# A change to a kernel

A Trainium2 kernel in raw Bass. Each change is traced through the code before it is run; then its result is given, and at the end why.

## The inputs

From the reference program:

~~~python
D_MODEL = 1024
BATCH = 1
SEQ = 128
DEPTH = 2
DEC_BATCH = 1
DEC_SEQ = 256
PAST_LEN = 128
GRID_W = 64
HEAD_DIM = 64
FOURIER_CH = D_MODEL // 4
FOURIER_GROUPS = 4
FOURIER_GW = FOURIER_CH // FOURIER_GROUPS
NA_DIM = D_MODEL - FOURIER_CH
NA_HEADS = NA_DIM // HEAD_DIM
NA_MAX_ROWS = 8
NA_COLS = 16
EVEN_IN = FOURIER_CH + 3 * NA_DIM
POOL_WINDOWS = (2, 4, 8, 16)
POOL_CH = D_MODEL // 4
POOL_GW = POOL_CH // len(POOL_WINDOWS)
RWKV_DIM = D_MODEL - POOL_CH
RWKV_HEADS = RWKV_DIM // HEAD_DIM
DECAY_LORA = 64
ICLR_LORA = 64
GATE_LORA = 128
RWKV_IN = 3 * RWKV_DIM + 2 * DECAY_LORA + 2 * ICLR_LORA + GATE_LORA
ODD_IN = POOL_CH + RWKV_IN
RW_SPLITS = (RWKV_DIM, 2 * RWKV_DIM, 3 * RWKV_DIM, 3 * RWKV_DIM + DECAY_LORA, 3 * RWKV_DIM + 2 * DECAY_LORA,
             3 * RWKV_DIM + 2 * DECAY_LORA + ICLR_LORA, 3 * RWKV_DIM + 2 * DECAY_LORA + 2 * ICLR_LORA)
D_FF = 2816
N_EXPERTS = 8
TOP_K = 2
D_FF_EXPERT = 1408
N_EVEN = (DEPTH + 1) // 2
N_ODD = DEPTH // 2
~~~

The reference program's inputs, by name, type and shape:

~~~text
x_prompt: float32 [1, 128, 1024]
x_sample: float32 [1, 256, 1024]
cache_na_k: float32 [1, 1, 128, 12, 64]
cache_na_v: float32 [1, 1, 128, 12, 64]
state_wkv: float32 [1, 1, 2, 12, 64, 64]
c: float32 [1, 1024]
c_ctx: float32 [1024]
mod_w: float32 [2, 1024, 6144]
mod_b: float32 [2, 6144]
norm_mix: float32 [2, 1024]
norm_ffn: float32 [2, 1024]
norm_final: float32 [1024]
na_w_in: float32 [1, 1024, 2560]
fourier_w: float32 [1, 4, 64, 64]
na_rel_bias: float32 [1, 12, 15, 31]
na_w_out: float32 [1, 1024, 1024]
ffn_w_gate: float32 [1, 1024, 2816]
ffn_w_up: float32 [1, 1024, 2816]
ffn_w_down: float32 [1, 2816, 1024]
rw_w_in: float32 [1, 1024, 2944]
pool_w: float32 [1, 4, 64, 64]
pool_scale: float32 [1, 256]
shift_mu: float32 [1, 2, 2688]
decay_w0: float32 [1, 2, 768]
decay_up: float32 [1, 2, 64, 768]
iclr_a0: float32 [1, 2, 768]
iclr_up: float32 [1, 2, 64, 768]
gate_up: float32 [1, 128, 768]
k_k: float32 [1, 768]
k_a: float32 [1, 768]
r_k: float32 [1, 12, 64]
gn_w: float32 [1, 768]
gn_b: float32 [1, 768]
rw_w_out: float32 [1, 1024, 1024]
router_w: float32 [1, 1024, 8]
router_b: float32 [1, 8]
moe_w_gate: float32 [1, 8, 1024, 1408]
moe_w_up: float32 [1, 8, 1024, 1408]
moe_w_down: float32 [1, 8, 1408, 1024]
~~~

## The kernel

This version passes the check below. Parts that the changes do not touch are left out, as marked.

~~~python
import math
from contextlib import ExitStack
import concourse.bass as bass
from concourse import mybir
F32 = mybir.dt.float32
F32R = mybir.dt.float32r
I32 = mybir.dt.int32
ALU = mybir.AluOpType
ACT = mybir.ActivationFunctionType
AX = mybir.AxisListType
P = 128
D = 1024
KT = D // P
SEQ, DEC = 128, 256
TOK = SEQ + DEC
TT = TOK // P
BANK = 512
HD = 64
PAIRS = 6
GRID_W, ROWS, WIN = 64, 4, 16
BIAS_ROW, BIAS_HEAD = 31, 15 * 31
FF = 2816
FFE = 1408
NE = 8
C = 64
NCH = TOK // C
RMS_EPS, GN_EPS, L2_EPS = 1e-6, 64e-5, 1e-12
DECAY = math.exp(-0.5)
LEVELS = (2, 4, 8, 16, 32)
MAX_ITEMS = 13
ITEM_COLS = 16
POOL_WINDOWS = (2, 4, 8, 16)
CONSTS = {}
# ... lines 34 to 39 left out
N_CONSTS = _at
def steps(names):
    names = list(names)
    place = {name: i for i, name in enumerate(names)}
    assert len(place) == len(names)
    given = []
    def inc(name):
        assert place[name] == len(given) % len(names), name
        given.append(name)
        return 1
    def at(name, j=0):
        return j * len(names) + place[name] + 1
    return inc, at
class Core:
    def __init__(self, nc, I, O):
        self.nc, self.I, self.O = nc, I, O
def build(nc, I, O):
    with ExitStack() as whole:
        R = Core(nc, I, O)
        R.sem = lambda name: whole.enter_context(nc.semaphore(name))
        R.passed = R.sem("wait_passed")
        R.sb = lambda name, shape, dt=F32: whole.enter_context(nc.sbuf_tensor(name, shape, dt))
        R.PS = whole.enter_context(nc.psum_tensor("banks", [P, 8, BANK], F32))
        R.B = [R.PS[:, i, :] for i in range(8)]
        R.X = R.sb("residual", [P, TT, D])
        R.HT = R.sb("normed_by_channel", [P, KT, TOK])
        R.ident = R.sb("identity", [P, P])
        R.spot = R.sb("spot", [P, 8])
        R.scale_col = R.sb("scale_columns", [P, 4, KT, 2])
        R.shift_col = R.sb("shift_columns", [P, 4, KT, 2])
        R.VT = R.sb("parameter_columns", [P, 50])
        R.ffn_gate = R.sb("ffn_gate_rows", [P, 2, D])
        R.cond = R.sb("silu_cond", [P, KT, 32])
        R.bias_rows = nc.dram_tensor("bias_rows", [P, 12 * 2 * ROWS * GRID_W], F32).ap()
        R.bias_spread = R.sem("bias_spread")
        R.x_loaded, R.mod_small = R.sem("x_loaded"), R.sem("mod_small_loaded")
        R.mod_loaded = [R.sem(f"mod_w_loaded{s}") for s in range(10)]
# ... lines 77 to 83 left out
def local(R):
    stack = ExitStack()
    return stack, lambda name, shape, dt=F32: stack.enter_context(R.nc.sbuf_tensor(name, shape, dt))
def tables_for(R, function, place):
    R.nc.scalar.activation(R.spot[:, place:place + 1], R.spot[:, 0:1], function)
def const(R, name):
    a, b = CONSTS[name]
    return R.I["consts"][:, a:b]
# ... lines 92 to 114 left out
            def _(dve):
                nc.vector.memset(R.spot[:, :], 1.0)
                nc.vector.memset(R.cond[:, :, :], 0.0).then_inc(cleared, 1)
            @block.tensor
            def _(pe):
                pe.wait_ge(load_rows, 7 * 16)
                pe.wait_ge(load_const, 16)
                nc.tensor.transpose(R.B[0][:, 0:50], rows[:, :], R.ident[0:50, 0:50]).then_inc(turned, 1)
            @block.scalar
            def _(act):
                act.wait_ge(turned, 1)
                nc.scalar.activation(R.VT[:, :], R.B[0][:, 0:50], ACT.Copy).then_inc(copied, 1)
                act.wait_ge(cleared, 1)
                nc.scalar.activation(R.cond[:, :, 0], R.B[0][:, 0:8], ACT.Silu)
                nc.scalar.activation(R.cond[:, :, 1], R.B[0][:, 8:16], ACT.Silu)
def modulation_buffers(R, sb):
    R.mod_w = sb("mod_w_slots", [P, len(R.mod_loaded), 2048])
    R.mod_bias, R.mod_pick = sb("mod_bias_row", [1, 3, 2048]), sb("pick", [P, 2, P])
def modulation_rows(R, sp):
    sp.dma_start(R.mod_bias[0:1, :, :], R.I["mod_b"][0:1, :].rearrange("a (g n) -> a g n", g=3)).then_inc(R.mod_small, 16)
    sp.dma_start(R.mod_pick[:, :, :], const(R, "pick").rearrange("p (c n) -> p c n", c=2)).then_inc(R.mod_small, 16)
def modulation_loads(R, sp, chunks):
    for u in chunks:
        g, k = divmod(u, KT)
        s = u % len(R.mod_loaded)
        sp.dma_start(R.mod_w[:, s, :], R.I["mod_w"][0, k * P:(k + 1) * P, g * 2048:(g + 1) * 2048]).then_inc(R.mod_loaded[s], 16)
def modulation(R, ahead):
    nc = R.nc
    stack, sb = local(R)
    with stack:
        W = R.mod_w
        bias, pick, small = R.mod_bias, R.mod_pick, R.mod_small
        one = sb("mod_one", [1, 32])
        M = sb("mod_rows", [P, 3, BANK])
# ... lines 149 to 161 left out
            def _(sp):
                for u in range(SLOTS, 3 * KT):
                    sp.wait_ge(used, u - SLOTS + 1)
                    modulation_loads(R, sp, [u])
                ahead(sp)
                sp.wait_ge(R.x_loaded, 32)
# ... lines 168 to 232 left out
def second_modulation(R):
    nc = R.nc
    stack, sb = local(R)
    with stack:
# ... lines 237 to 240 left out
        A = R.mod_sums
# ... lines 242 to 260 left out
            def _(act):
                for i in range(0, 8, 2):
                    _, c, to, h = gates[i]
                    act.wait_ge(pe_done, pe_at(f"gate{i}"))
                    nc.scalar.activation(to[:, c, h * BANK:(h + 1) * BANK], R.B[i][:, :], ACT.Copy)
# ... lines 266 to 279 left out
def normed(R, n, ahead=None):
    nc = R.nc
    stack, sb = local(R)
    with stack:
        XN = sb(f"scaled{n}", [P, TT, D])
# ... lines 285 to 293 left out
                def _(sp):
                    ahead(sp)
# ... lines 296 to 311 left out
            def _(dve):
                dve.wait_ge(act_done, act_at("squares"))
                nc.vector.tensor_scalar(ms[:, :], ss[:, :], 1.0 / D, RMS_EPS, ALU.mult, ALU.add).then_inc(dve_done, dve_inc("mean"))
                dve.wait_ge(act_done, act_at("root"))
                nc.vector.reciprocal(rs[:, :], rt[:, :]).then_inc(dve_done, dve_inc("rstd"))
                dve.wait_ge(dve_done, dve_at("rstd"))
                nc.vector.tensor_scalar(XN[:, 1, :], R.X[:, 1, :], rs[:, 1:2], None, ALU.mult).then_inc(dve_done, dve_inc("scaled1"))
                for k in range(1, KT, 2):
                    dve.wait_ge(turned, k + 1)
                    for c, cols in ((0, slice(0, SEQ)), (1, slice(SEQ, TOK))):
                        nc.vector.tensor_scalar(R.HT[:, k, cols], R.B[k][:, cols], R.scale_col[:, n, k, c:c + 1],
                                                R.shift_col[:, n, k, c:c + 1], ALU.mult, ALU.add)
            @block.tensor
            def _(pe):
                pe.wait_ge(act_done, act_at("scaled2"))
                pe.wait_ge(dve_done, dve_at("scaled1"))
                for k in range(KT):
                    for t in range(TT):
                        mm = nc.tensor.transpose(R.B[k][:, t * P:(t + 1) * P], XN[:, t, k * P:(k + 1) * P], R.ident[:, :])
                    mm.then_inc(turned, 1)
def layer0(R):
    whole, sb = local(R)
# ... lines 334 to 351 left out
                    def first_pair(sp):
                        for m in range(3):
                            qkv_load(R, sp, m, 0)
                        ctx_k_load(R, sp, 0)
                        ctx_v_load(R, sp, 0)
                    fourier(R, ahead=first_pair)
                    attention(R, ahead=lambda sp: mixed_loads(R, sp, R.I["na_w_out"][0]))
                    def first_tiles(sp):
                        for p in range(2):
                            dense_loads(R, sp, p, p * P)
# ... lines 362 to 369 left out
def fourier_buffers(R, sb):
    R.f_w = sb("fourier_w_in", [P, KT, 256])
    R.f_tables = sb("dft_channels", [P, 256]), sb("dft_latent", [P, 4, DEC]), sb("dft_prompt", [P, 2, SEQ])
    R.f_w_in, R.f_tables_in = R.sem("fw_in"), R.sem("fw_tables")
def fourier_loads(R, sp):
    dc, ds, dp = R.f_tables
    sp.dma_start(R.f_w[:, :, :], R.I["na_w_in"][0].rearrange("(k p) n -> p k n", p=P)[:, :, 0:256]).then_inc(R.f_w_in, 16)
    sp.dma_start(dc[:, :], const(R, "dft_c")).then_inc(R.f_tables_in, 16)
    sp.dma_start(ds[:, :, :], const(R, "dft_s").rearrange("p (a n) -> p a n", a=4)).then_inc(R.f_tables_in, 16)
    sp.dma_start(dp[:, :, :], const(R, "dft_p").rearrange("p (a n) -> p a n", a=2)).then_inc(R.f_tables_in, 16)
def fourier(R, ahead):
    nc = R.nc
    stack, sb = local(R)
    with stack:
        W, (dc, ds, dp) = R.f_w, R.f_tables
        GW = sb("group_w", [P, 2, P])
        fT = sb("fourier_in", [P, 2, TOK])
        XCS = sb("channel_dft", [P, TT, 2, 256])
# ... lines 388 to 395 left out
            def _(dve):
                nc.vector.memset(GW[:, :, :], 0.0).then_inc(zero, 1)
            @block.sync
            def _(sp):
                sp.wait_ge(zero, 1)
                for g in range(4):
                    sp.dma_start(GW[64 * (g % 2):64 * (g % 2) + 64, g // 2, 64 * (g % 2):64 * (g % 2) + 64],
                                 R.I["fourier_w"][0, g]).then_inc(gw, 16)
                ahead(sp)
            @block.gpsimd
            def _(pool):
                rows_of = R.bias_rows.rearrange("(a c) (h t r k) -> a t h c r k", a=2, h=12, t=2, r=ROWS)
                for i in range(ROWS):
                    for r in range(ROWS):
                        src = bass.AP(R.I["na_rel_bias"].tensor, (7 - i + r) * BIAS_ROW + 15,
                                      [[BIAS_HEAD, 12], [-1, GRID_W], [1, GRID_W]])
                        pool.dma_start(rows_of[i % 2, i // 2, :, :, r, :], src).then_inc(R.bias_spread, 16)
# ... lines 413 to 456 left out
def attention_buffers(R, sb):
    R.qkv_w, R.ctx_k, R.ctx_v = sb("qkv_w", [P, 3, KT, P]), sb("ck", [P, P]), sb("cv", [P, P])
    R.qkv_in = [R.sem(f"{m}_w_loaded") for m in "qkv"]
    R.ctx_k_in, R.ctx_v_in = R.sem("ctx_k_loaded"), R.sem("ctx_v_loaded")
def qkv_load(R, sp, m, c):
    w_in = R.I["na_w_in"][0].rearrange("(k p) n -> p k n", p=P)
    sp.dma_start(R.qkv_w[:, m, :, :], w_in[:, :, 256 + 768 * m:1024 + 768 * m][:, :, bass.ds(c, P)]).then_inc(R.qkv_in[m], 16)
def ctx_k_load(R, sp, c):
    sp.dma_start(R.ctx_k[:, :], R.I["cache_na_k"][0, 0].rearrange("n h d -> n (h d)")[:, bass.ds(c, P)]).then_inc(R.ctx_k_in, 16)
def ctx_v_load(R, sp, c):
    sp.dma_start(R.ctx_v[:, :], R.I["cache_na_v"][0, 0].rearrange("n h d -> n (h d)")[:, bass.ds(c, P)]).then_inc(R.ctx_v_in, 16)
def attention(R, ahead):
    nc = R.nc
    stack, sb = local(R)
    with stack:
        W, ck, cv = R.qkv_w, R.ctx_k, R.ctx_v
        qT, kT = sb("qT", [P, TOK]), sb("kT", [P, TOK])
        V = sb("v", [P, TT, P])
# ... lines 475 to 477 left out
        S = sb("scores", [P, 2, TOK])
        Pn = sb("probs", [P, 2, TOK])
        PT = sb("probs_T", [P, 2, TOK])
# ... lines 481 to 495 left out
        def bias_loads(sp, j):
            sp.dma_start(bias[:, :, :, :], R.bias_rows.rearrange("p (j n) -> p j n", j=PAIRS)[:, bass.ds(j, 1), :]
                         .rearrange("p a (h t n) -> p (a h) t n", h=2, t=2)).then_inc(b_loaded, 16)
# ... lines 499 to 528 left out
            def _(pool):
                with pool.Fori(0, PAIRS) as j:
                    pool.wait_ge(dve_done, dve_at("kp", j))
                    pool.dma_start(nk[:, bass.ds(j * P, P)], kp[:, :]).then_inc(stored, 16)
                    pool.dma_start(nv[:, bass.ds(j * P, P)], V[:, 0, :]).then_inc(stored, 16)
                pool.wait_ge(stored, 32 * PAIRS)
# ... lines 535 to 557 left out
                    def scores(u):
                        h, t = units[u]
                        rows = slice(64 * h, 64 * h + 64)
                        if u >= 2:
                            pe.wait_ge(dve_done, dve_at(f"s{u - 2}", j))
                        if t == 0:
                            mm = nc.tensor.matmul(R.B[u % 2][:, 0:SEQ], qT[rows, 0:SEQ], kT[rows, 0:SEQ], start=True, stop=True)
                        else:
                            q = qT[rows, t * P:(t + 1) * P]
                            nc.tensor.matmul(R.B[u % 2][:, 0:DEC], q, kT[rows, SEQ:TOK], start=True, stop=True)
                            mm = nc.tensor.matmul(R.B[u % 2][:, DEC:TOK], q, ckT[rows, :], start=True, stop=True)
                        mm.then_inc(pe_done, pe_inc(f"s{u}"))
# ... lines 570 to 649 left out
                    def weighed(u):
                        n = SEQ if units[u][1] == 0 else TOK
                        dve.wait_ge(act_done, act_at(f"exp{u}", j))
                        nc.vector.reciprocal(inv[:, u:u + 1], tot[:, u:u + 1]).then_inc(dve_done, dve_inc(f"inv{u}"))
                        dve.wait_ge(dve_done, dve_at(f"inv{u}", j))
                        nc.vector.tensor_scalar(Pn[:, u % 2, 0:n], Pn[:, u % 2, 0:n], inv[:, u:u + 1], None, ALU.mult).then_inc(dve_done, dve_inc(f"p{u}"))
# ... lines 656 to 660 left out
def mixed_buffers(R, sb, l):
    R.w_out, R.w_out_in = sb(f"w_out{l}", [P, KT, D]), [R.sem(f"w_out{l}_{q}") for q in range(4)]
def mixed_loads(R, sp, w_out):
    for q in range(4):
        sp.dma_start(R.w_out[:, 2 * q:2 * q + 2, :], w_out[2 * q * P:(2 * q + 2) * P, :].rearrange("(k p) n -> p k n", p=P))\
            .then_inc(R.w_out_in[q], 16)
def mixed(R, l, ahead):
    nc = R.nc
    stack, sb = local(R)
    with stack:
        W, loaded = R.w_out, R.w_out_in
        Y = sb(f"gated{l}", [P, 6, BANK])
# ... lines 673 to 675 left out
            def _(sp):
                ahead(sp)
            @block.tensor
            def _(pe):
                for t in range(TT):
                    for h in range(2):
                        for k in range(KT):
                            if t == 0 and h == 0 and k % 2 == 0:
                                pe.wait_ge(loaded[k // 2], 16)
                            mm = nc.tensor.matmul(R.B[2 * t + h][:, :], R.MT[:, k, t * P:(t + 1) * P], W[:, k, h * BANK:(h + 1) * BANK],
                                                  start=(k == 0), stop=(k == KT - 1))
                        mm.then_inc(done, 1)
            @block.scalar
            def _(act):
                tables_for(R, ACT.Sqrt, 1)
            @block.vector
            def _(dve):
                for u in range(6):
                    t, h = divmod(u, 2)
                    dve.wait_ge(done, u + 1)
                    nc.vector.tensor_tensor(Y[:, u, :], R.B[u][:, :], R.mix_gate[:, min(t, 1), h * BANK:(h + 1) * BANK], ALU.mult)\
                        .then_inc(gated, 1)
            @block.gpsimd
            def _(pool):
                for u in range(6):
                    t, h = divmod(u, 2)
                    x = R.X[:, t, h * BANK:(h + 1) * BANK]
                    pool.wait_ge(gated, u + 1)
                    nc.gpsimd.tensor_tensor(x, x, Y[:, u, :], ALU.add)
def dense_buffers(R, sb):
    R.gu_w, R.gu_in = sb("gate_up_w", [P, 2, 2, KT, P]), [R.sem(f"gate_up_loaded{p}") for p in range(2)]
def dense_loads(R, sp, p, c):
    for m, name in enumerate(("ffn_w_gate", "ffn_w_up")):
        w = R.I[name][0].rearrange("(k p) n -> p k n", p=P)
        sp.dma_start(R.gu_w[:, p, m, :, :], w[:, :, bass.ds(c, P)]).then_inc(R.gu_in[p], 16)
def dense_ffn(R):
    nc = R.nc
    stack, sb = local(R)
    NF = FF // P
    with stack:
        W, loaded = R.gu_w, R.gu_in
        G = sb("hidden", [P, NF, TOK])
        sil = sb("silu", [P, 2, TOK])
        ND = 3
        WD = sb("down_w", [P, ND, 2, D])
        Y = sb("ffn_gated", [P, 6, BANK])
        MW = sb("next_mod_w", [P, 3, 2 * D])
# ... lines 723 to 730 left out
            def _(sp):
                with sp.Fori(0, NF // 2 - 1) as i:
                    c = sp.snap(i * (2 * P) + 2 * P)
                    for p in range(2):
                        sp.wait_ge(tile_done, 2 * i + p + 3)
                        dense_loads(R, sp, p, c + p * P)
# ... lines 737 to 782 left out
            def _(act):
                act.sem_inc(gate_free, 2)
                with act.Fori(0, NF // 2) as i:
                    for p in range(2):
                        act.wait_ge(tile_done, 2 * i + p + 3)
                        act.wait_ge(up_free, 2 * i + p + 1)
                        nc.scalar.activation(sil[:, p, :], R.B[2 * p][:, 0:TOK], ACT.Silu).then_inc(gate_free, 1)
# ... lines 790 to 794 left out
                def gated_tiles(i):
                    for p in range(2):
                        dve.wait_ge(gate_free, 2 * i + p + 3)
                        nc.vector.tensor_tensor(G[:, :, :].rearrange("p f n -> p (f n)")[:, bass.ds(i * (2 * TOK) + p * TOK, TOK)],
                                                sil[:, p, :], R.B[2 * p + 1][:, 0:TOK], ALU.mult).then_inc(up_free, 1)
# ... lines 800 to 822 left out
        R.MT = sb("mixed_by_channel1", [P, KT, TOK])
# ... lines 824 to 834 left out
PARAMS = ("w0_f", "w0_b", "a0_f", "a0_b", "k_k", "k_a", "r_k", "gn_w", "gn_b", "prev_r", "prev_k", "prev_v",
          "next_r", "next_k", "next_v", "self_r", "self_k", "self_v", "half_w0_f", "half_w0_b", "half_a0_f", "half_a0_b",
          "one_less_k_a")
N_PARAMS = len(PARAMS)
PAD = 16
PADDED = PAD + SEQ + PAD + DEC + PAD
LINE = TOK + 3
STREAMS = ((0, SEQ, 0), (SEQ, TOK, 1))
def pool_lora(R, ahead):
    nc = R.nc
    stack, sb = local(R)
    with stack:
        W = sb("pool_lora_w", [P, KT, 640])
# ... lines 848 to 850 left out
        GW = sb("pool_w_pairs", [P, 2, P])
# ... lines 852 to 868 left out
                def put(a):
                    nonlocal q
                    n = a.shape[0] // P
                    sp.dma_start(rows[q:q + n, :], a.rearrange("(r p) -> r p", p=P)).then_inc(r_in, 16)
                    q += n
# ... lines 874 to 976 left out
CHAINS = [(1, 0, [2, 3, 4, 5], 3), (1, 1, [5, 4, 3, 2], 3), (0, 0, [0, 1], 0), (0, 1, [1, 0], 0)]
SLOTS = 8
CHAIN_STEPS = [(s, n) for s in range(4) for n, ch in enumerate(CHAINS) if s < len(ch[2])]
def before_slot(d, chunk):
    return next(first + chunks.index(chunk) for _, dr, chunks, first in CHAINS if dr == d and chunk in chunks)
def scan_buffers(R, sb):
    R.rkv_w, R.lora_up, R.state_in = sb("rkv_w", [P, 3, KT, P]), sb("lora_up", [P, 3, P]), sb("state_in", [HD, 2, 2, HD])
    R.scan_masks, R.same_head, R.chunk_starts = sb("scan_masks", [P, 2, 8, P]), sb("same_head", [P, P]), sb("chunk_starts", [P, TOK])
    R.rk_w_in, R.v_w_in, R.lora_up_in, R.state_in_loaded, R.scan_consts_in = (
        R.sem(n) for n in ("rk_w_in", "v_w_in", "lora_up_in", "state_in_loaded", "scan_consts_in"))
def rkv_loads(R, q, c, ms):
    w_dram = R.I["rw_w_in"][0].rearrange("(k p) n -> p k n", p=P)
    for m in ms:
        q.dma_start(R.rkv_w[:, m, :, :], w_dram[:, :, 256 + 768 * m:1024 + 768 * m][:, :, bass.ds(c, P)]).then_inc(R.rk_w_in if m < 2 else R.v_w_in, 16)
def pair_loads(R, q, c, h):
    ups = [R.I[n][0].rearrange("d l n -> (d l) n") for n in ("decay_up", "iclr_up")] + [R.I["gate_up"][0]]
    for m in range(3):
        q.dma_start(R.lora_up[:, m, :], ups[m][:, bass.ds(c, P)]).then_inc(R.lora_up_in, 16)
    st_in = R.I["state_wkv"][0, 0].rearrange("d h v k -> v d h k")
    for d in range(2):
        q.dma_start(R.state_in[:, d, :, :], st_in[:, d, bass.ds(h, 2), :]).then_inc(R.state_in_loaded, 16)
def scan_loads(R, sp):
    rkv_loads(R, sp, 0, range(3))
    pair_loads(R, sp, 0, 0)
    sp.dma_start(R.scan_masks[:, :, :, :], const(R, "masks").rearrange("p (d i n) -> p d i n", d=2, i=8)).then_inc(R.scan_consts_in, 16)
    sp.dma_start(R.same_head[:, :], const(R, "halves")).then_inc(R.scan_consts_in, 16)
    sp.dma_start(R.chunk_starts[:, :], const(R, "chunk")).then_inc(R.scan_consts_in, 16)
def rwkv(R):
    nc = R.nc
    stack, sb = local(R)
    with stack:
        W, up, s0, masks, halves, chunk = R.rkv_w, R.lora_up, R.state_in, R.scan_masks, R.same_head, R.chunk_starts
# ... lines 1009 to 1015 left out
        ET = sb("chunk_decay", [P, 2, NCH])
# ... lines 1017 to 1021 left out
        TM = sb("token_major", [P, TT, 7, P])
        LB = TM[:, 0, 0:3, :].rearrange("p q n -> p (q n)")
        AT, Q1, BT, Q2, T, TI, XM = (sb(n, [P, TT, 4, P]) for n in ("A_T", "Q1_T", "B_T", "Q2_T", "inv", "inv_T", "masked"))
        BV = km[:, :, :].rearrange("p a n -> p (a n)").rearrange("p (t q n) -> p t q n", t=TT, q=4)
        U = nka[:, :, :].rearrange("p a n -> p (a n)").rearrange("p (t d h n) -> p t d h n", t=TT, d=2, h=2)
        NN = T[:, :, :, :].rearrange("p t q n -> p (t q n)")[:, 0:TT * 4 * HD].rearrange("p (t q n) -> p t q n", t=TT, q=4)
        MX = E3[:, :, :].rearrange("p a n -> p (a n)").rearrange("p (t d n) -> p t d n", t=TT, d=2)
        ST = sb("states", [P, 2, SLOTS, HD])
        OS, so = E4[:, 0, :], sb("state_out", [HD, 2, P])
        rk, bonus, y = D0, D1, mid
        B = R.B
        w_in, wv_in, up_in, s_in, c_in, stored = R.rk_w_in, R.v_w_in, R.lora_up_in, R.state_in_loaded, R.scan_consts_in, R.sem("state_stored")
        NL = len(LEVELS)
# ... lines 1035 to 1037 left out
        RAW_BANK = (6, 7, 0)
# ... lines 1039 to 1067 left out
        of = lambda name, par=par: par[:, PARAMS.index(name):PARAMS.index(name) + 1]
# ... lines 1069 to 1107 left out
                def project(m, ks=range(KT)):
                    for k in ks:
                        mm = nc.tensor.matmul(B[RAW_BANK[m]][:, 0:TOK], W[:, m, k, :], R.HT[:, k, :], start=(k == 0), stop=(k == KT - 1))
                    if k == KT - 1:
                        mm.then_inc(projected, proj_inc("rkv"[m]))
# ... lines 1113 to 1271 left out
                def copy_raw(m, j):
                    act.wait_ge(projected, proj_at("rkv"[m], j))
                    for a0, b0, s in STREAMS:
                        i = nc.scalar.activation(raw[:, m, 1 + a0 + s:1 + b0 + s], B[RAW_BANK[m]][:, a0:b0], ACT.Copy)
                    i.then_inc(raw_ready, raw_inc("rkv"[m]))
# ... lines 1277 to 1492 left out
                    turn(j, True)
                turn(PAIRS - 1, False)
def moe(R):
    stack, sb = local(R)
    with stack:
        R.H = sb("normed_by_token", [P, TT, D])
        R.place = sb("place_in_item", [P, TT, ITEM_COLS])
        R.weight = sb("weight_in_item", [P, TT, ITEM_COLS])
        R.slots = sb("slot_numbers", [P, P])
        R.items = sb("item_experts", [1, ITEM_COLS + 1], I32)
        router_buffers(R, sb)
        expert_buffers(R, sb)
        def first_loads(sp):
            router_loads(R, sp)
            first_expert(R, sp)
        normed(R, 3, ahead=first_loads)
        routed(R)
        experts(R)
def router_buffers(R, sb):
    R.router = sb("router_cols", [P, KT, NE]), sb("router_bias", [1, NE])
    R.router_consts = sb("before_token", [P, P]), sb("all_ones", [P, P]), sb("item_numbers", [P, ITEM_COLS]), sb("lower_first", [P, NE])
    R.router_in = R.sem("router_loaded")
def router_loads(R, sp):
    RW, rb = R.router
    before, ones, item, lower = R.router_consts
    sp.dma_start(RW[:, :, :], R.I["router_w"][0].rearrange("(k p) e -> p k e", p=P)).then_inc(R.router_in, 16)
    sp.dma_start(rb[:, :], R.I["router_b"]).then_inc(R.router_in, 16)
    for buf, name in ((before, "before"), (ones, "ones"), (R.slots, "slot"), (item, "item"), (lower, "lower8")):
        sp.dma_start(buf[:, :], const(R, name)).then_inc(R.router_in, 16)
def routed(R):
    nc = R.nc
    stack, sb = local(R)
    with stack:
        (RW, rb), (before, ones, item, lower), one = R.router, R.router_consts, sb("router_one", [1, P])
        lg, eq, o1, o2, mk, cb, rank = (sb(f"route_{n}", [P, TT, NE]) for n in ("logits", "equal", "first", "second", "mask", "combine", "rank"))
        m1, m2, rm, df, g1, g2 = (sb(f"route_{n}", [P, TT]) for n in ("max1", "max2", "pick", "diff", "gate1", "gate2"))
        cnt, nb, big, end, start = (sb(f"expert_{n}", [P, NE]) for n in ("count", "blocks", "third", "end", "start"))
        own, low, prod = (sb(f"item_{n}", [P, ITEM_COLS, NE]) for n in ("owner", "low", "product"))
        base, ex, itf = sb("item_base", [P, ITEM_COLS]), sb("item_expert", [P, ITEM_COLS]), sb("item_row", [1, ITEM_COLS + 1])
        loaded = R.router_in
        turned, t_out = R.sem("h_turned"), R.sem("h_copied")
        pe_done = R.sem("route_pe_done")
        pe_inc, pe_at = steps(["logits", "rank"])
        act_done = R.sem("route_act_done")
        act_inc, act_at = steps(["exp"])
        dve_done = R.sem("route_dve_done")
        dve_inc, dve_at = steps(["one", "lg", "m1", "eq1", "pr1", "rm1", "o1", "lg2", "m2", "eq2", "pr2", "rm2", "o2", "df",
                                         "den", "g1", "g2", "mask", "c1", "c2", "cb", "cnt", "nb1", "nb2", "nb", "end", "start",
                                         "low", "own0", "own", "ps", "bs", "b1", "base", "pe", "ex", "ex1", "row", "items", "rk1", "rk2"]
                        + [x for t in range(TT) for x in (f"pp{t}", f"pl{t}", f"place{t}", f"pw{t}", f"w{t}")])
        with nc.Block() as block:
            @block.tensor
            def _(pe):
                pe.wait_ge(loaded, 7 * 16)
                pe.wait_ge(dve_done, dve_at("one"))
                for t in range(TT):
                    for k in range(KT):
                        nc.tensor.matmul(R.B[0][:, t * NE:(t + 1) * NE], R.HT[:, k, t * P:(t + 1) * P], RW[:, k, :], start=(k == 0), stop=False)
                    mm = nc.tensor.matmul(R.B[0][:, t * NE:(t + 1) * NE], one[0:1, :], rb[0:1, :], start=False, stop=True)
                mm.then_inc(pe_done, pe_inc("logits"))
                for t in range(TT):
                    for h in range(2):
                        for k in range(4):
                            mm = nc.tensor.transpose(R.B[2 + 2 * t + h][:, k * P:(k + 1) * P], R.HT[:, 4 * h + k, t * P:(t + 1) * P], R.ident[:, :])
                        mm.then_inc(turned, 1)
                pe.wait_ge(dve_done, dve_at("mask"))
                for t in range(TT):
                    for s in range(t):
                        nc.tensor.matmul(R.B[1][:, t * NE:(t + 1) * NE], ones[:, :], mk[:, s, :], start=(s == 0), stop=False)
                    nc.tensor.matmul(R.B[1][:, t * NE:(t + 1) * NE], before[:, :], mk[:, t, :], start=(t == 0), stop=True)
                for s in range(TT):
                    mm = nc.tensor.matmul(R.B[1][:, TT * NE:(TT + 1) * NE], ones[:, :], mk[:, s, :], start=(s == 0), stop=(s == TT - 1))
                mm.then_inc(pe_done, pe_inc("rank"))
            @block.scalar
            def _(act):
                for u in range(2 * TT):
                    act.wait_ge(turned, u + 1)
                    nc.scalar.activation(R.H[:, u // 2, (u % 2) * BANK:(u % 2 + 1) * BANK], R.B[2 + u][:, :], ACT.Copy)
                act.wait_ge(dve_done, dve_at("df"))
                nc.scalar.activation(g2[:, :], df[:, :], ACT.Exp).then_inc(act_done, act_inc("exp"))
            @block.vector
            def _(dve):
                v = nc.vector
                wide = lambda x: x.unsqueeze(2).broadcast_to([P, TT, NE])
                per_e = lambda x: x.unsqueeze(1).broadcast_to([P, ITEM_COLS, NE])
                per_i = lambda x: x.unsqueeze(2).broadcast_to([P, ITEM_COLS, NE])
                v.memset(one[:, :], 1.0).then_inc(dve_done, dve_inc("one"))
                dve.wait_ge(loaded, 7 * 16)
                dve.wait_ge(pe_done, pe_at("logits"))
                v.tensor_copy(lg[:, :, :], R.B[0][:, 0:TT * NE].rearrange("p (t e) -> p t e", t=TT)).then_inc(dve_done, dve_inc("lg"))
                dve.wait_ge(dve_done, dve_at("lg"))
                for n, (m, o) in enumerate(((m1, o1), (m2, o2)), 1):
                    v.tensor_reduce(m[:, :], lg[:, :, :], AX.X, ALU.max).then_inc(dve_done, dve_inc(f"m{n}"))
                    dve.wait_ge(dve_done, dve_at(f"m{n}"))
                    v.tensor_tensor(eq[:, :, :], lg[:, :, :], wide(m[:, :]), ALU.is_equal).then_inc(dve_done, dve_inc(f"eq{n}"))
                    dve.wait_ge(dve_done, dve_at(f"eq{n}"))
                    v.tensor_tensor(eq[:, :, :], eq[:, :, :], lower[:, :].unsqueeze(1).broadcast_to([P, TT, NE]), ALU.mult).then_inc(dve_done, dve_inc(f"pr{n}"))
                    dve.wait_ge(dve_done, dve_at(f"pr{n}"))
                    v.tensor_reduce(rm[:, :], eq[:, :, :], AX.X, ALU.max).then_inc(dve_done, dve_inc(f"rm{n}"))
                    dve.wait_ge(dve_done, dve_at(f"rm{n}"))
                    v.tensor_tensor(o[:, :, :], eq[:, :, :], wide(rm[:, :]), ALU.is_equal).then_inc(dve_done, dve_inc(f"o{n}"))
                    dve.wait_ge(dve_done, dve_at(f"o{n}"))
                    if n == 1:
                        v.scalar_tensor_tensor(out=lg[:, :, :], in0=o1[:, :, :], scalar=-1e30, in1=lg[:, :, :], op0=ALU.mult, op1=ALU.add).then_inc(dve_done, dve_inc("lg2"))
                        dve.wait_ge(dve_done, dve_at("lg2"))
                v.tensor_tensor(df[:, :], m2[:, :], m1[:, :], ALU.subtract).then_inc(dve_done, dve_inc("df"))
                dve.wait_ge(act_done, act_at("exp"))
                v.tensor_scalar(g1[:, :], g2[:, :], 1.0, None, ALU.add).then_inc(dve_done, dve_inc("den"))
                dve.wait_ge(dve_done, dve_at("den"))
                v.reciprocal(g1[:, :], g1[:, :]).then_inc(dve_done, dve_inc("g1"))
                dve.wait_ge(dve_done, dve_at("g1"))
                v.tensor_tensor(g2[:, :], g2[:, :], g1[:, :], ALU.mult).then_inc(dve_done, dve_inc("g2"))
                dve.wait_ge(dve_done, dve_at("g2"))
                v.tensor_tensor(mk[:, :, :], o1[:, :, :], o2[:, :, :], ALU.add).then_inc(dve_done, dve_inc("mask"))
                dve.wait_ge(dve_done, dve_at("mask"))
                v.tensor_tensor(o1[:, :, :], o1[:, :, :], wide(g1[:, :]), ALU.mult).then_inc(dve_done, dve_inc("c1"))
                v.tensor_tensor(o2[:, :, :], o2[:, :, :], wide(g2[:, :]), ALU.mult).then_inc(dve_done, dve_inc("c2"))
                dve.wait_ge(dve_done, dve_at("c2"))
                v.tensor_tensor(cb[:, :, :], o1[:, :, :], o2[:, :, :], ALU.add).then_inc(dve_done, dve_inc("cb"))
                dve.wait_ge(dve_done, dve_at("cb"))
                dve.wait_ge(pe_done, pe_at("rank"))
                v.tensor_copy(rank[:, :, :], R.B[1][:, 0:TT * NE].rearrange("p (t e) -> p t e", t=TT))
                v.tensor_copy(cnt[:, :], R.B[1][:, TT * NE:(TT + 1) * NE]).then_inc(dve_done, dve_inc("cnt"))
                dve.wait_ge(dve_done, dve_at("cnt"))
                v.tensor_scalar(nb[:, :], cnt[:, :], float(P), 1.0, ALU.is_gt, ALU.add).then_inc(dve_done, dve_inc("nb1"))
                v.tensor_scalar(big[:, :], cnt[:, :], float(2 * P), None, ALU.is_gt).then_inc(dve_done, dve_inc("nb2"))
                dve.wait_ge(dve_done, dve_at("nb2"))
                v.tensor_tensor(nb[:, :], nb[:, :], big[:, :], ALU.add).then_inc(dve_done, dve_inc("nb"))
                dve.wait_ge(dve_done, dve_at("nb"))
                v.tensor_tensor_scan(end[:, :], ones[:, 0:NE], nb[:, :], 0.0, ALU.mult, ALU.add).then_inc(dve_done, dve_inc("end"))
                dve.wait_ge(dve_done, dve_at("end"))
                v.tensor_tensor(start[:, :], end[:, :], nb[:, :], ALU.subtract).then_inc(dve_done, dve_inc("start"))
                dve.wait_ge(dve_done, dve_at("start"))
                v.tensor_tensor(low[:, :, :], per_i(item[:, :]), per_e(start[:, :]), ALU.is_ge).then_inc(dve_done, dve_inc("low"))
                v.tensor_tensor(own[:, :, :], per_i(item[:, :]), per_e(end[:, :]), ALU.is_lt).then_inc(dve_done, dve_inc("own0"))
                dve.wait_ge(dve_done, dve_at("own0"))
                v.tensor_tensor(own[:, :, :], own[:, :, :], low[:, :, :], ALU.mult).then_inc(dve_done, dve_inc("own"))
                dve.wait_ge(dve_done, dve_at("own"))
                v.tensor_tensor(prod[:, :, :], own[:, :, :], per_e(start[:, :]), ALU.mult).then_inc(dve_done, dve_inc("ps"))
                dve.wait_ge(dve_done, dve_at("ps"))
                v.tensor_reduce(base[:, :], prod[:, :, :], AX.X, ALU.add).then_inc(dve_done, dve_inc("bs"))
                dve.wait_ge(dve_done, dve_at("bs"))
                v.tensor_tensor(base[:, :], item[:, :], base[:, :], ALU.subtract).then_inc(dve_done, dve_inc("b1"))
                dve.wait_ge(dve_done, dve_at("b1"))
                v.tensor_scalar(base[:, :], base[:, :], float(P), None, ALU.mult).then_inc(dve_done, dve_inc("base"))
                dve.wait_ge(dve_done, dve_at("base"))
                v.tensor_tensor(prod[:, :, :], own[:, :, :], per_e(lower[:, :]), ALU.mult).then_inc(dve_done, dve_inc("pe"))
                dve.wait_ge(dve_done, dve_at("pe"))
                v.tensor_reduce(ex[:, :], prod[:, :, :], AX.X, ALU.add).then_inc(dve_done, dve_inc("ex"))
                dve.wait_ge(dve_done, dve_at("ex"))
                v.tensor_copy(itf[0:1, ITEM_COLS:ITEM_COLS + 1], end[0:1, NE - 1:NE])
                v.tensor_scalar(ex[0:1, :], ex[0:1, :], 1.0, None, ALU.max).then_inc(dve_done, dve_inc("ex1"))
                dve.wait_ge(dve_done, dve_at("ex1"))
                v.tensor_scalar(itf[0:1, 0:ITEM_COLS], ex[0:1, :], -1.0, float(NE), ALU.mult, ALU.add).then_inc(dve_done, dve_inc("row"))
                dve.wait_ge(dve_done, dve_at("row"))
                v.tensor_copy(R.items[:, :], itf[:, :]).then_inc(dve_done, dve_inc("items"))
                v.scalar_tensor_tensor(out=rank[:, :, :], in0=rank[:, :, :], scalar=1e4, in1=mk[:, :, :], op0=ALU.add, op1=ALU.mult).then_inc(dve_done, dve_inc("rk1"))
                dve.wait_ge(dve_done, dve_at("rk1"))
                v.tensor_scalar(rank[:, :, :], rank[:, :, :], -1e4, None, ALU.add).then_inc(dve_done, dve_inc("rk2"))
                dve.wait_ge(dve_done, dve_at("rk2"))
                for t in range(TT):
                    v.tensor_tensor(prod[:, :, :], own[:, :, :], per_e(rank[:, t, :]), ALU.mult).then_inc(dve_done, dve_inc(f"pp{t}"))
                    dve.wait_ge(dve_done, dve_at(f"pp{t}"))
                    v.tensor_reduce(R.place[:, t, :], prod[:, :, :], AX.X, ALU.add).then_inc(dve_done, dve_inc(f"pl{t}"))
                    dve.wait_ge(dve_done, dve_at(f"pl{t}"))
                    v.tensor_tensor(R.place[:, t, :], R.place[:, t, :], base[:, :], ALU.subtract).then_inc(dve_done, dve_inc(f"place{t}"))
                    v.tensor_tensor(prod[:, :, :], own[:, :, :], per_e(cb[:, t, :]), ALU.mult).then_inc(dve_done, dve_inc(f"pw{t}"))
                    dve.wait_ge(dve_done, dve_at(f"pw{t}"))
                    v.tensor_reduce(R.weight[:, t, :], prod[:, :, :], AX.X, ALU.add).then_inc(dve_done, dve_inc(f"w{t}"))
                    dve.wait_ge(dve_done, dve_at(f"w{t}"))
RAW, SPLIT, DOWN_RAW, DOWN_SPLIT = 4, 4, 8, 3
GU_CHUNKS, DOWN_CHUNKS = 2 * KT, FFE // P
EARLY = 2
def expert_buffers(R, sb):
    R.e_w, R.e_down = sb("expert_gate_up", [P, RAW, FFE]), sb("expert_down", [P, DOWN_RAW, D])
    R.e_w_in, R.e_down_in = [R.sem(f"gate_up_in{s}") for s in range(RAW)], [R.sem(f"down_in{s}") for s in range(DOWN_RAW)]
def gate_up_load(R, q, e, u):
    k, m = divmod(u, 2)
    w = R.I[("moe_w_gate", "moe_w_up")[m]]
    q.dma_start(R.e_w[:, u % RAW, :], w[0, bass.ds(e, 1), k * P:(k + 1) * P, :].rearrange("a p n -> (a p) n")).then_inc(R.e_w_in[u % RAW], 16)
def down_load(R, q, e, f):
    q.dma_start(R.e_down[:, f % DOWN_RAW, :], R.I["moe_w_down"][0, bass.ds(e, 1), f * P:(f + 1) * P, :].rearrange("a p n -> (a p) n"))\
        .then_inc(R.e_down_in[f % DOWN_RAW], 16)
def first_expert(R, sp):
    for u in range(RAW):
        gate_up_load(R, sp, 0, u)
def experts(R):
    nc = R.nc
    stack, sb = local(R)
    with stack:
        raw, raw_down, w_in, d_in = R.e_w, R.e_down, R.e_w_in, R.e_down_in
        WH, WL = sb("gate_up_high", [P, SPLIT, FFE], F32R), sb("gate_up_low", [P, SPLIT, FFE], F32R)
        DH, DL = sb("down_high", [P, DOWN_SPLIT, D], F32R), sb("down_low", [P, DOWN_SPLIT, D], F32R)
        hgH, hgL = sb("gathered_high", [P, KT, P], F32R), sb("gathered_low", [P, KT, P], F32R)
        gu = sb("expert_hidden", [P, FFE])
        guTH, guTL = sb("hidden_T_high", [P, DOWN_CHUNKS, P], F32R), sb("hidden_T_low", [P, DOWN_CHUNKS, P], F32R)
        Y = sb("expert_out", [P, D])
        G, GW, GT = (sb(n, [P, TT, P]) for n in ("one_hot", "one_hot_weighted", "scatter"))
        acc = R.HT[:, :, :].rearrange("p k n -> p (k n)").rearrange("p (t d) -> p t d", t=TT)
        B = R.B
        high, low, d_high, d_low = (R.sem(n) for n in ("gate_up_high_ready", "gate_up_low_ready", "down_high_ready", "down_low_ready"))
        w_used, d_used = R.sem("gate_up_multiplied"), R.sem("down_multiplied")
        down_uses = [len(range(s, DOWN_CHUNKS, DOWN_RAW)) for s in range(DOWN_RAW)]
        CH = ((0, 512), (512, 1024), (1024, FFE))
        pe_done = R.sem("exp_pe_done")
        pe_inc, pe_at = steps(["t0", "t1", "t2", "tw"] + [f"sc{u}" for u in range(6)])
        act_done = R.sem("exp_act_done")
        act_inc, act_at = steps(["silu", "t0", "t1", "t2", "y"])
        dve_done = R.sem("exp_dve_done")
        dve_inc, dve_at = steps(["GW", "gu", "tw", "t0", "t1", "t2", "y"])
        one_hot, gathered = R.sem("one_hot_ready"), R.sem("tokens_gathered")
        g_high, g_low = ([R.sem(f"gathered_{n}{h}") for h in range(2)] for n in ("high", "low"))
        gather_inc, gather_at = steps(["first half", "second half"])
        added = R.sem("scatter_added")
        zero = R.sem("acc_cleared")
        n_items = lambda e: e.value_load(R.items[0:1, ITEM_COLS:ITEM_COLS + 1], min_val=NE, max_val=MAX_ITEMS)
        expert_of = lambda q, i: q.value_load(R.items[0:1, bass.ds(i, 1)], min_val=0, max_val=NE - 1)
        all_multiplied = lambda i: GU_CHUNKS * i + (GU_CHUNKS + SPLIT)
        down_finished = lambda i: DOWN_CHUNKS * i + (DOWN_CHUNKS + 1)
        with nc.Block() as block:
            @block.sync
            def _(sp):
                n = n_items(sp)
                with sp.Fori(0, n) as i:
                    e, following = expert_of(sp, i), expert_of(sp, i + 1)
                    for u in range(RAW, GU_CHUNKS + RAW):
                        sp.wait_ge(low, GU_CHUNKS * i + (u - RAW + 1))
                        sp.sem_inc(R.passed, 1)
                        gate_up_load(R, sp, e if u < GU_CHUNKS else following, u % GU_CHUNKS)
                for s in range(RAW):
                    sp.wait_ge(w_in[s], n * (16 * GU_CHUNKS // RAW) + 16)
                    sp.sem_inc(R.passed, 1)
            @block.gpsimd
            def _(pool):
                n = n_items(pool)
                for f in range(DOWN_CHUNKS):
                    if f >= DOWN_RAW:
                        pool.wait_ge(d_low, f - DOWN_RAW + 1)
                    down_load(R, pool, 0, f)
                with pool.Fori(1, n) as i:
                    e = expert_of(pool, i)
                    for f in range(DOWN_CHUNKS):
                        pool.wait_ge(d_low, DOWN_CHUNKS * i + max(f - DOWN_RAW + 1, 0))
                        pool.sem_inc(R.passed, 1)
                        down_load(R, pool, e, f)
            @block.tensor
            def _(pe):
                pe.sem_inc(w_used, SPLIT)
                pe.sem_inc(d_used, 1)
                def gather(i):
                    pe.wait_ge(one_hot, i + 1)
                    for k in range(KT):
                        for t in range(TT):
                            mm = nc.tensor.matmul(B[6 + k // 4][:, (k % 4) * P:(k % 4 + 1) * P], R.H[:, t, k * P:(k + 1) * P], G[:, t, :],
                                                  start=(t == 0), stop=(t == TT - 1))
                        if k % 4 == 3:
                            mm.then_inc(gathered, gather_inc(("first half", "second half")[k // 4]))
                def split_product(out, a, b, first, last):
                    nc.tensor.matmul(out, a[0], b[0], start=first, stop=False)
                    nc.tensor.matmul(out, a[0], b[1], start=False, stop=False)
                    return nc.tensor.matmul(out, a[1], b[0], start=False, stop=last)
                n = n_items(pe)
                gather(0)
                with pe.Fori(0, n) as i:
                    for u in range(GU_CHUNKS):
                        k, m = divmod(u, 2)
                        s = u % SPLIT
                        pe.wait_ge(low, GU_CHUNKS * i + (u + 1))
                        if u % KT == 0:
                            pe.wait_ge(g_low[u // KT], i + 1)
                        for c, (a, b) in enumerate(CH):
                            if k == 0:
                                pe.wait_ge(added, 6 * i + (3 * m + c + 1))
                            mm = split_product(B[3 * m + c][:, 0:b - a], (hgH[:, k, :], hgL[:, k, :]), (WH[:, s, a:b], WL[:, s, a:b]),
                                               k == 0, k == KT - 1)
                        mm.then_inc(w_used, 1)
                    gather(i + 1)
                    pe.wait_ge(dve_done, dve_at("gu", i))
                    for c in range(3):
                        fs = range(4 * c, min(4 * c + 4, DOWN_CHUNKS))
                        for f in fs:
                            mm = nc.tensor.transpose(B[c][:, (f % 4) * P:(f % 4 + 1) * P], gu[:, f * P:(f + 1) * P], R.ident[:, :])
                        mm.then_inc(pe_done, pe_inc(f"t{c}"))
                    pe.wait_ge(g_low[1], i + 2)
                    for t in range(TT):
                        mm = nc.tensor.transpose(B[7][:, t * P:(t + 1) * P], GW[:, t, :], R.ident[:, :])
                    mm.then_inc(pe_done, pe_inc("tw"))
                    pe.wait_ge(g_low[0], i + 2)
                    pe.wait_ge(dve_done, dve_at("tw", i))
                    for f in range(DOWN_CHUNKS):
                        pe.wait_ge(d_low, DOWN_CHUNKS * i + (f + 1))
                        if f % 4 == 0:
                            pe.wait_ge(dve_done, dve_at(f"t{f // 4}", i))
                        s = f % DOWN_SPLIT
                        for h in range(2):
                            cols = slice(h * BANK, (h + 1) * BANK)
                            mm = split_product(B[6 + h][:, :], (guTH[:, f, :], guTL[:, f, :]), (DH[:, s, cols], DL[:, s, cols]),
                                               f == 0, f == DOWN_CHUNKS - 1)
                        mm.then_inc(d_used, 1)
                    pe.wait_ge(act_done, act_at("y", i))
                    pe.wait_ge(dve_done, dve_at("y", i))
                    pe.sem_inc(R.passed, 1)
                    for u in range(6):
                        t, h = divmod(u, 2)
                        nc.tensor.matmul(B[u][:, :], GT[:, t, :], Y[:, h * BANK:(h + 1) * BANK], start=True, stop=True).then_inc(pe_done, pe_inc(f"sc{u}"))
            @block.scalar
            def _(act):
                n = n_items(act)
                def keep_gathered(i):
                    for h in range(2):
                        act.wait_ge(gathered, gather_at(("first half", "second half")[h], i))
                        nc.scalar.activation(hgH[:, 4 * h:4 * h + 4, :], B[6 + h][:, :].rearrange("p (k n) -> p k n", k=4), ACT.Copy).then_inc(g_high[h], 1)
                def split_down(f, i):
                    act.wait_ge(d_used, DOWN_CHUNKS * i + (max(f - DOWN_SPLIT + 1, 0) + 1))
                    act.wait_ge(d_in[f % DOWN_RAW], 16 * down_uses[f % DOWN_RAW] * i + 16 * (f // DOWN_RAW + 1))
                    nc.scalar.activation(DH[:, f % DOWN_SPLIT, :], raw_down[:, f % DOWN_RAW, :], ACT.Copy).then_inc(d_high, 1)
                def split_gate_up(u, i):
                    act.wait_ge(w_used, GU_CHUNKS * i + (u + 1))
                    act.wait_ge(w_in[u % RAW], (16 * GU_CHUNKS // RAW) * i + 16 * (u // RAW + 1))
                    nc.scalar.activation(WH[:, u % SPLIT, :], raw[:, u % RAW, :], ACT.Copy).then_inc(high, 1)
                keep_gathered(0)
                for u in range(EARLY):
                    split_gate_up(u, 0)
                with act.Fori(0, n) as i:
                    for u in range(EARLY, GU_CHUNKS):
                        split_gate_up(u, i)
                    for f in range(DOWN_SPLIT):
                        split_down(f, i)
                    act.wait_ge(w_used, all_multiplied(i) - 1)
                    for c, (a, b) in enumerate(CH):
                        ins = nc.scalar.activation(gu[:, a:b], B[c][:, 0:b - a], ACT.Silu)
                    ins.then_inc(act_done, act_inc("silu"))
                    keep_gathered(i + 1)
                    for c in range(3):
                        fs = slice(4 * c, min(4 * c + 4, DOWN_CHUNKS))
                        w = (fs.stop - fs.start) * P
                        act.wait_ge(pe_done, pe_at(f"t{c}", i))
                        nc.scalar.activation(guTH[:, fs, :], B[c][:, 0:w].rearrange("p (k n) -> p k n", n=P), ACT.Copy).then_inc(act_done, act_inc(f"t{c}"))
                    for f in range(DOWN_SPLIT, DOWN_CHUNKS):
                        split_down(f, i)
                    for u in range(EARLY):
# ... lines 1834 to 1837 left out
            def _(dve):
# ... lines 1839 to 1841 left out
                def mark(i):
                    for t in range(TT):
                        ins = v.tensor_scalar(G[:, t, :], R.slots[:, :], R.place[:, t, bass.ds(i, 1)], None, ALU.is_equal)
                    ins.then_inc(one_hot, 1)
                def keep_gathered(i):
                    for h in range(2):
                        ks = slice(4 * h, 4 * h + 4)
                        dve.wait_ge(g_high[h], i + 1)
                        v.tensor_tensor(hgL[:, ks, :], B[6 + h][:, :].rearrange("p (k n) -> p k n", k=4), hgH[:, ks, :], ALU.subtract).then_inc(g_low[h], 1)
                def split_down(f, i):
                    dve.wait_ge(d_high, DOWN_CHUNKS * i + (f + 1))
                    s = f % DOWN_SPLIT
                    v.tensor_tensor(DL[:, s, :], raw_down[:, f % DOWN_RAW, :], DH[:, s, :], ALU.subtract).then_inc(d_low, 1)
                def split_gate_up(u, i):
                    dve.wait_ge(high, GU_CHUNKS * i + (u + 1))
                    v.tensor_tensor(WL[:, u % SPLIT, :], raw[:, u % RAW, :], WH[:, u % SPLIT, :], ALU.subtract).then_inc(low, 1)
                mark(0)
                v.memset(acc, 0.0).then_inc(zero, 1)
# ... lines 1860 to 1863 left out
                with dve.Fori(0, n) as i:
# ... lines 1865 to 1869 left out
                    for u in range(EARLY, GU_CHUNKS):
                        split_gate_up(u, i)
                    for f in range(DOWN_SPLIT):
                        split_down(f, i)
                    dve.wait_ge(w_used, all_multiplied(i))
# ... lines 1875 to 1881 left out
                    for c in range(3):
# ... lines 1883 to 1885 left out
                        v.tensor_tensor(guTL[:, fs, :], B[c][:, 0:w].rearrange("p (k n) -> p k n", n=P), guTH[:, fs, :], ALU.subtract)\
                            .then_inc(dve_done, dve_inc(f"t{c}"))
                    for f in range(DOWN_SPLIT, DOWN_CHUNKS):
                        split_down(f, i)
                    split_gate_up(GU_CHUNKS, i)
# ... lines 1891 to 1900 left out
def finish(R):
    nc = R.nc
    stack, sb = local(R)
    with stack:
        XN = sb("final", [P, TT, D])
# ... lines 1906 to 1915 left out
            def _(sp):
                sp.dma_start(wrow[:, :], R.I["norm_final"].partition_broadcast(P)).then_inc(w_loaded, 16)
                ys = R.O["y_sample"][0].rearrange("(t p) d -> p t d", p=P)
                for t in range(TT):
                    sp.wait_ge(dve_done, dve_at(f"y{t}"))
                    sp.dma_start(R.O["y_prompt"][0] if t == 0 else ys[:, t - 1, :], XN[:, t, :]).then_inc(stored, 16)
                sp.wait_ge(stored, 16 * TT)
            @block.scalar
            def _(act):
                tables_for(R, ACT.Sqrt, 5)
                for t in range(TT):
                    act.wait_ge(dve_done, dve_at(f"x{t}"))
                    nc.scalar.activation(XN[:, t, :], R.X[:, t, :], ACT.Square, accum_out=ss[:, t:t + 1]).then_inc(act_done, act_inc(f"square{t}"))
                act.wait_ge(dve_done, dve_at("mean"))
                nc.scalar.activation(rt[:, :], ms[:, :], ACT.Sqrt).then_inc(act_done, act_inc("root"))
# ... lines 1931 to 1947 left out
    def put(name, x):
        lo, hi = CONSTS[name]
        a[:, lo:hi] = np.asarray(x, np.float32).reshape(P, hi - lo)
# ... lines 1951 to 1953 left out
    same = (p // 64 == f // 64)
# ... lines 1955 to 1990 left out
_OUTS = [("y_prompt", (1, SEQ, D)), ("y_sample", (1, DEC, D)), ("new_k", (1, 1, SEQ, 12, HD)),
         ("new_v", (1, 1, SEQ, 12, HD)), ("new_state", (1, 1, 2, 12, HD, HD))]
def kernel(**inputs):
    import numpy as np
    from concourse import bacc
    from concourse.bass_utils import run_bass_kernel_spmd
    nc = bacc.Bacc("TRN2", target_bir_lowering=False, num_devices=1)
    arrays = {f"in_{n}": np.ascontiguousarray(a) for n, a in inputs.items()}
    arrays["in_consts"] = constants(np)
    I = {n[3:]: nc.dram_tensor(n, a.shape, mybir.dt.from_np(a.dtype), kind="ExternalInput").ap() for n, a in arrays.items()}
    O = {n: nc.dram_tensor(f"out_{n}", s, F32, kind="ExternalOutput").ap() for n, s in _OUTS}
    build(nc, I, O)
    r = run_bass_kernel_spmd(nc, [arrays], core_ids=[0])
    return tuple(r.results[0][f"out_{n}"] for n, _ in _OUTS)
~~~

## The check

Each version is built for the chip and then run in the instruction-level simulator with its race detector on. The run must end, and the outputs must be finite and agree with the reference within bounds. A version can fail by a data race, a semaphore race, a deadlock, NaN or inf, wrong values, a read of memory that it has not written, or a refusal by the build. The simulator fills memory that was never written with NaN and refuses most reads of bytes that still belong to an earlier tile.

## Change 1, to the kernel above

~~~diff
--- before.py
+++ after.py
@@ -1660,7 +1660,7 @@
                     dve.wait_ge(dve_done, dve_at(f"pw{t}"))
                     v.tensor_reduce(R.weight[:, t, :], prod[:, :, :], AX.X, ALU.add).then_inc(dve_done, dve_inc(f"w{t}"))
                     dve.wait_ge(dve_done, dve_at(f"w{t}"))
-RAW, SPLIT, DOWN_RAW, DOWN_SPLIT = 4, 4, 8, 3
+RAW, SPLIT, DOWN_RAW, DOWN_SPLIT = 4, 4, 7, 3
 GU_CHUNKS, DOWN_CHUNKS = 2 * KT, FFE // P
 EARLY = 2
 def expert_buffers(R, sb):
~~~

### Trace

1. The diff has one hunk, one line: `RAW, SPLIT, DOWN_RAW, DOWN_SPLIT = 4, 4, 7, 3`, so `DOWN_RAW` goes from 8 to 7. It touches the buffer `expert_down` (`[P, DOWN_RAW, D]`), the list `R.e_down_in`, the indices `f % DOWN_RAW`, the thresholds `f - DOWN_RAW + 1`, `f // DOWN_RAW + 1`, and `down_uses`. PSUM banks, `DH`, `DL` and the gate/up side are untouched.

2. Space. `R.e_down` shrinks from 8 × 4096 to 7 × 4096 bytes per partition, 4 KiB less, with one semaphore fewer. The new size, 28,672 bytes, keeps later fp32 tensors aligned to 4 bytes.

3. Slot map. `DOWN_CHUNKS` is 1408 / 128 = 11. Chunks 0..10 take slots 0,1,2,3,4,5,6,0,1,2,3. `len(range(s, DOWN_CHUNKS, DOWN_RAW))` gives 2,2,2,2,1,1,1, which sums to 11. Does each load increment the semaphore its reader watches? `down_load` uses `R.e_down_in[f % DOWN_RAW]`, and `split_down` on ScalarE waits on `d_in[f % DOWN_RAW]`, the same index in both buffer and semaphore.

4. ScalarE thresholds: `16 * down_uses[f % DOWN_RAW] * i + 16 * (f // DOWN_RAW + 1)`. For item 0, chunk 3 waits for 16 on slot 3 and chunk 10 for 32. For item 1, chunk 3 waits for 48 and chunk 10 for 64; chunk 6 waits for 32 on slot 6, which gains 16 per item. For item 12, chunk 10 waits for 32·12 + 32 = 416. Every number equals the loads made into that slot up to and including that chunk.

5. Slot reuse in the first item. `pool.wait_ge(d_low, f - DOWN_RAW + 1)` now begins at f = 7 with value 1; f = 8, 9, 10 wait for 2, 3, 4. Chunk 7 overwrites slot 0, held by chunk 0. `d_low` reaches 1 when VectorE has finished its subtraction of chunk 0 from `raw_down`; that instruction came after `d_high`, set by ScalarE's completed copy. Both readers have thus finished. Chunk 10 overwrites chunk 3 at `d_low` 4, likewise closed.

6. Reuse in the loop. For i = 1, chunks 0..6 wait for `max(f - 6, 0)` = 0 above 11, so all of item 0 has been split. Chunk 7 waits for 12, chunk 10 for 15. In a middle item, i = 6, chunk 0 waits for 66 and chunk 10 for 70. At i = 12 they are 132 and 136. Chunk f − 7 of the same item is the occupant in each later case, and its low half is number 11i + f − 6. The counts match.

7. Can two DMAs share one `d_in` semaphore in flight? The Trainium skill's DMA page warns that partial counts of two such transfers can satisfy a wait early. On slot 3, chunk 10 is issued only after `d_low` 11i + 4. That count includes chunk 3, whose ScalarE copy first saw the full 32i + 16. The next item's chunk 3 follows `d_low` 11(i + 1), after chunk 10's full 32i + 32 was seen. At most one transfer per semaphore is outstanding.

8. Does the tighter ring form a cycle? Previously the last load needed three splits, all made before the hidden values are used; chunk 10 now needs the fourth. Splitting chunk 3 needs `d_used` at 11i + 2, reached when TensorE multiplies chunk 0. TensorE gets there with `d_low` 11i + 1, the hidden transposes and their `t0` copies; none of these reads chunk 10. ScalarE and VectorE split chunks 3..9 before 10, and slots 3..6 and then 0..2 supply those. Chunks 7..9 need only splits 0..2. GpSimd can block at f = 10 without holding anyone, because its block carries only these down loads. When split 3 lands it issues chunk 10, so the chain advances.

9. Ends. Every issued down load belongs to an item under n and is awaited by ScalarE; no extra load is issued, and the SyncE tail waits only on `w_in`. A literal 8 in the omitted lines of `experts` cannot be seen; every printed user takes `DOWN_RAW` by name.

10. Weighing: addresses, counts and reuse guards all follow the constant together. The riskiest new access is chunk 10's DMA into slot 3 over chunk 3, closed by `pool.wait_ge(d_low, f - DOWN_RAW + 1)` and its loop form. The expected cost is only some lost prefetch, and a pass is forecast.

Verdict before the run: it passes the check (chance of passing: 95 in 100).

### Result

The version passed the check.

## Why change 1 passed

A near version failed with a data race:

~~~text
RaceCondition: Single-core race (core 0)
WRITE(expert_gate_up) without proper synchronization with prior op WRITE(expert_gate_up) that updates gate_up_in0 to 64, but this WRITE only waited on gate_up_in0 >= 48. Both are SDMA packets (numbered per (queue, engine) ring, over the whole run, in the order their producers registered them): prior is packets on HWDGE queue of SP (qSPDynamicHW) engines 0,1,2,3,4,5,6,7,8,9,10,11,12,13,14,15 (#224 on engine 0); current is packets on HWDGE queue of SP (qSPDynamicHW) engines 0,1,2,3,4,5,6,7,8,9,10,11,12,13,14,15 (#225 on engine 0): same ring (engine 0), but no packet from #224 up to (not includin [cut]
[cut]
~~~

From that version to this one:

~~~diff
--- before.py
+++ after.py
@@ -1661,5 +1661,5 @@
                     v.tensor_reduce(R.weight[:, t, :], prod[:, :, :], AX.X, ALU.add).then_inc(dve_done, dve_inc(f"w{t}"))
                     dve.wait_ge(dve_done, dve_at(f"w{t}"))
-RAW, SPLIT, DOWN_RAW, DOWN_SPLIT = 5, 4, 6, 3
+RAW, SPLIT, DOWN_RAW, DOWN_SPLIT = 4, 4, 7, 3
 GU_CHUNKS, DOWN_CHUNKS = 2 * KT, FFE // P
 EARLY = 2
~~~

The weak point is that 11 chunks do not divide by 7 slots. One item ends with chunk 10 in slot 3, and the next starts again at slot 0. A guard that only counts back 7 loads would then free the wrong occupant.

The down ring avoids this. `pool.wait_ge(d_low, DOWN_CHUNKS * i + max(f - DOWN_RAW + 1, 0))` holds chunk 0 of item 1 until `d_low` is 11, so every earlier chunk is split first. Chunk 10 of that item waits for 15, past chunk 3. `down_uses` (2,2,2,2,1,1,1) gives the loads per item on each semaphore, 16 counts each, so ScalarE's thresholds agree.

The gate/up ring has no such floor: `sp.wait_ge(low, GU_CHUNKS * i + (u - RAW + 1))` counts back `RAW` loads across the item boundary. With `RAW` 5, chunk 15 sits in slot 0 and is the fourth load there, so `gate_up_in0` reaches 64. The next load, u = 16, is chunk 0 of the following expert, again slot 0. It waits only for `low` 12, which covers chunk 10 (48). That matches the message's 64 against 48: the prior write is chunk 15, and the current one is chunk 0 of the following expert. With `RAW` 4, 16 divides evenly and load u always replaces u − 4.

The deciding rule comes from the code: a reuse wait must cover the slot's last occupant.

The trace in hindsight. The forecast was right. Step 6 decided it: `d_low` at least 11 before chunk 0 of item 1, then 12 for chunk 7 and 15 for chunk 10. Recounted, steps 3 to 7 hold: uses sum to 11, thresholds are 48, 64 and 416, and the waits at item 12 are 132 and 136. Step 8's `d_used` at 11i + 2 is also right. 

Step 9 left open a literal 8 in omitted lines of `experts`; the run shows that nothing there breaks this version. The pass also settles step 8's deadlock question in the simulator. Behaviour on a chip is not run.

To carry over. When a ring's slot count changes and slots are numbered `chunk % slots` afresh for each item, check the item boundary: either the count divides the chunks per item, or the first reloads wait for their slot's last occupant, for example by waiting for the whole previous item.
